# A change to a kernel

A Trainium2 kernel in raw Bass. Each change is traced through the code before it is run; then its result is given, and at the end why.

## The inputs

From the reference program:

~~~python
D_MODEL = 2048
BATCH = 1
SEQ = 256
DEPTH = 1
N_MIXERS = 4
MEM_LEN = 256
RMS_EPS = 1e-6
NEG = -1e30
BIG = 1e30
SSD_EXPAND = 2
SSD_D_INNER = SSD_EXPAND * D_MODEL
SSD_HEAD_DIM = 64
SSD_N_HEADS = SSD_D_INNER // SSD_HEAD_DIM
SSD_N_GROUPS = 8
SSD_HPG = SSD_N_HEADS // SSD_N_GROUPS
SSD_D_STATE = 128
SSD_CONV = 4
SSD_CHUNK = 128
SSD_CONV_DIM = SSD_D_INNER + 2 * SSD_N_GROUPS * SSD_D_STATE
SSD_IN_DIM = SSD_D_INNER + SSD_CONV_DIM + SSD_N_HEADS
NSA_HEAD_DIM = 128
NSA_N_HEADS = D_MODEL // NSA_HEAD_DIM
NSA_KV_GROUPS = 4
NSA_HPG = NSA_N_HEADS // NSA_KV_GROUPS
NSA_KV_DIM = NSA_KV_GROUPS * NSA_HEAD_DIM
NSA_CMP_BLOCK = 32
NSA_CMP_STRIDE = 16
NSA_CMP_HIDDEN = 256
NSA_SLC_BLOCK = 64
NSA_TOPK = 16
NSA_N_LOCAL = 2
NSA_WINDOW = 512
NSA_Q_BLOCK = 64
NSA_WIN_Q_BLOCK = 128
NSA_IN_DIM = NSA_N_HEADS * NSA_HEAD_DIM + 6 * NSA_KV_DIM + 3 * NSA_N_HEADS
SGU_CHUNK = 128
SGU_WIDTH = 2 * D_MODEL
SGU_GROUPS = 8
SGU_GROUP_DIM = SGU_WIDTH // SGU_GROUPS
XA_HEADS = 4
def setup_inputs(seed=0):
    out = dict(first_inputs(seed))
    for name, value in second_inputs(seed + 1).items():
        if name != "x":
            out[name + "_2"] = value
    return out
def setup_inputs(seed=0):
    import zlib
    import numpy as np
    out = dict(_drawn_inputs(seed))
    spreads = {}
    factors = {'ffn_conv_b': 3.42,
     'kv_norm_g_2': 8.0,
     'fgate_b_2': 64.0,
     'norm1_g_2': 5.354,
     'norm2_g_2': 8.0,
     'conv_b_2': 8.0,
     'final_g_2': 7.958}
    for name, (base, spread) in spreads.items():
        noise = np.random.default_rng([zlib.crc32(name.encode()), seed]).standard_normal(out[name].shape)
        drawn = base * np.exp(spread * noise) if base else spread * noise
        out[name] = __import__('jax').numpy.asarray(drawn.astype(out[name].dtype))
    for name, factor in factors.items():
        out[name] = (out[name] * factor).astype(out[name].dtype)
    return out
~~~

## The kernel

This version passes the check below. Parts that the changes do not touch are left out, as marked.

~~~python
from contextlib import ExitStack
import numpy as np
import concourse.bass as bass
from concourse import mybir
F32 = mybir.dt.float32
F32R = mybir.dt.float32r
ALU = mybir.AluOpType
ACT = mybir.ActivationFunctionType
AX_X = mybir.AxisListType.X
P = 128
L = 256
TT = L // P
D = 2048
KC = D // P
BLK = 512
NB = D // BLK
# ... lines 17 to 19 left out
GROUPS, HPG, HD, NST = 8, 8, 64, 128
HEADS = GROUPS * HPG
DI = HEADS * HD
XS_COL, B_COL, C_COL, DT_COL = DI, 2 * DI, 2 * DI + GROUPS * NST, 2 * DI + 2 * GROUPS * NST
CONV_CH = (DI + 2 * GROUPS * NST) // P
SSD_TAPS = 4
# ... lines 26 to 28 left out
FC = F // P
FB = F // BLK
FFN_TAPS = 3
# ... lines 32 to 62 left out
U_SSD = 0
BCD = 2 * NST + HEADS
U_WOUT = U_SSD + 3 * GROUPS
# ... lines 66 to 76 left out
E_DT, E_BC, E_Z = 1, 2, 3
# ... lines 78 to 84 left out
X_WOUT = 0
# ... lines 86 to 89 left out
N_X, N_Y, N_P1, N_H1, N_MEM, N_P2, N_H2, N_P3, N_1, N_CKV, N_2, N_FIN = range(12)
# ... lines 91 to 110 left out
def _in2_banks():
# ... lines 112 to 120 left out
        use[name, i] = (b, n[b])
        n[b] += 1
# ... lines 123 to 129 stand in the diff
_at = [0] * 4
for _name, _uses in T_PLAN:
    TB[_name] = tuple(_at)
# ... lines 133 to 135 left out
        self.eng, self.sem, self.n, self.reg, self.per = eng, sem, 0, None, 0
# ... lines 137 to 145 left out
        self.reg, self.per, self.start = reg, per, self.n
# ... lines 147 to 150 left out
def program(nc, I, out):
    with ExitStack() as ctx:
        def sb(name, shape, dt=F32):
            return ctx.enter_context(nc.sbuf_tensor(name, shape, dt))
        def sem(name):
            return ctx.enter_context(nc.semaphore(name))
        hT = sb("hT", [P, KC, 2, L], F32R)
        hT_hi, hT_lo = hT[:, :, 0, :], hT[:, :, 1, :]
# ... lines 159 to 161 left out
        big = sb("big", [P, FC * L])
# ... lines 163 to 171 left out
        stat = sb("stat", [P, 48])
        bigc = big[:, :].rearrange("p (c t) -> p c t", t=L)
# ... lines 174 to 176 left out
        xn_big = big[:, 0:TT * D].rearrange("p (a n) -> p a n", a=TT)
        tmp_big = big[:, TT * D:2 * TT * D].rearrange("p (a n) -> p a n", a=TT)
# ... lines 179 to 181 left out
        ssq_parts = sb("ssq_parts", [P, TT * NB])
        half = sb("half", [P, 2])
        mx = sb("mx", [P, 4])
        den = sb("den", [P, 4])
        rden = sb("rden", [P, 4])
        idle = sb("idle", [P, 14])
        rows = tmp_big[:, 0, 0:NROWT * P].rearrange("p (r f) -> p r f", f=P)
        ssd_m = x[:, 0:8 * L].rearrange("p (h t) -> p h t", t=L)
        xdt = x[:, 2048:3072].rearrange("p (a n) -> p a n", a=TT)
        yg = x[:, 3072:4096].rearrange("p (a n) -> p a n", a=TT)
        zs = big[:, 8192:9216].rearrange("p (a n) -> p a n", a=TT)
# ... lines 193 to 198 stand in the diff
        dt = vb[:, 0:128].rearrange("p (a h) -> p a h", a=TT)
        da = vb[:, 128:256].rearrange("p (a h) -> p a h", a=TT)
# ... lines 201 to 207 left out
        acsT = big[0:HEADS, 6400:6656]
        ssd_diag = big[:, 6656:6912].rearrange("p (a t) -> p a t", a=TT)
        sp_tmp = [big[:, 5376 + 128 * k:5376 + 128 * (k + 1)] for k in range(8)]
# ... lines 211 to 257 left out
        T = [ctx.enter_context(nc.psum_tensor(f"T{k}", [P, BLK], F32)) for k in range(4)]
        T2 = [t[:, :].rearrange(bank2, t=L) for t in T]
# ... lines 260 to 269 left out
        quad_used = sem("quad_used")
        proj_evac = sem("proj_evac")
        tf = [sem(f"t{b}_full") for b in range(4)]
        te = [sem(f"t{b}_empty") for b in range(4)]
        xs_hi, xs_lo = sem("xs_hi"), sem("xs_lo")
# ... lines 275 to 286 left out
        acs_landed, diff_made, diff_ready = sem("acs_landed"), sem("diff_made"), sem("diff_ready")
# ... lines 288 to 293 stand in the diff
        x_back, gain_landed, x_new, x_spilled = sem("x_back"), sem("gain_landed"), sem("x_new"), sem("x_spilled")
# ... lines 295 to 311 left out
        def quad(buf, j, n):
# ... lines 313 to 318 stand in the diff
            return g * 3 + TB["ssd"][1]
        def t1_back(g):
            return g * 3 + (TB["ssd"][1] + 1)
        def t1_off(g):
            return g * 3 + (TB["ssd"][1] + 2)
        def col(name, k):
            return cols[:, bass.ds(k + COLS[name][0], 1)]
        def landed(unit):
            return 16 * (unit + 1 - (unit > U_ODD))
        def chunk(a, k):
            return a[:, bass.ds(k, 1), :].rearrange("p c t -> p (c t)")
        def keys(tt, causal=True):
# ... lines 331 to 341 left out
        def xa_full(engine, b, use):
            engine.wait_ge(tf[b], TB["xa"][b] + use + 1)
        def xa_taken(engine, b, use):
            engine.wait_ge(te[b], TB["xa"][b] + use + 1)
# ... lines 346 to 360 left out
        def in2_full(engine, name, i):
            b, n = IN2_USE[name, i]
            engine.wait_ge(tf[b], TB["in2"][b] + n + 1)
        def in2_taken(engine, name, i):
            b, n = IN2_USE[name, i]
            engine.wait_ge(te[b], TB["in2"][b] + n + 1)
# ... lines 367 to 374 left out
        def acc_landed(engine, k, unit, tt, nb):
            if tt == TT - 1 and nb == NB - 1:
                engine.wait_ge(quad_used, 4 * unit)
# ... lines 378 to 388 left out
        FFN = {1: (U_UP1, E_UP1, TB["up1"], "ffn_conv_w", "ffn_conv_b"),
# ... lines 390 to 408 left out
        def _(sp):
            def load_up(q, w, c0, n, first=False, js=range(4)):
                for j in js:
                    if not first:
                        sp.wait_ge(lo_ready, q - 3 + j)
                    sp.dma_start(quad(raw, j, n), w[:, 4 * j:4 * j + 4, bass.ds(c0, n)]).then_inc(raw_landed[j], 16)
# ... lines 415 to 484 left out
        def _(pool):
            nc.gpsimd.memset(ident[:, :], 0.0).then_inc(pool_own, 1)
            nc.gpsimd.memset(ones[:, :], 1.0).then_inc(pool_own, 1)
            nc.gpsimd.memset(half[:, :], -0.5).then_inc(pool_own, 1)
# ... lines 489 to 497 left out
            def inverse_root(n, tiles=range(TT)):
                for tt in tiles:
                    r = rstd(n)[:, tt:tt + 1]
                    pool.wait_ge(ms_done, nth(n, tt))
                    nc.gpsimd.tensor_tensor(r, ssq(n)[:, tt:tt + 1], half[:, 0:1], ALU.pow).then_inc(rstd_done, 1)
            summed = Chain(pool, pool_sums)
            def branch_root(post, scale=None):
# ... lines 505 to 512 left out
                nc.gpsimd.tensor_scalar(s1, s1, 1.0 / D, EPS, ALU.mult, ALU.add).then_inc(ms_done, 1)
# ... lines 514 to 525 left out
            def exponents(g):
                pool.dma_start(ssd_m, bass.AP(acsT_d.tensor, g * (HPG * L), [[0, P], [L, HPG], [1, L]]))\
                    .then_inc(acs_landed, 16)
                pool.wait_ge(acs_landed, g * 16 + 16)
                for c in range(TT):
                    e = ssd_m[:, :, c * P:(c + 1) * P]
                    at_s = acs[:, c, bass.ds(g * HPG, HPG)].unsqueeze(2).broadcast_to([P, HPG, P])
                    ins = nc.gpsimd.tensor_tensor(e, e, at_s, ALU.subtract)
                ins.then_inc(diff_made, 1)
# ... lines 535 to 547 stand in the diff
                for k, half_ in enumerate(mem_cols[tt]):
                    pool.dma_start(half_, I["mem"][0, tt * P:(tt + 1) * P, k * 1024:(k + 1) * 1024]).then_inc(mem_landed[tt], 16)
            inverse_root(N_P1, (0,))
            branch_root(N_P1, rstd(N_Y))
            inverse_root(N_H1)
# ... lines 553 to 567 left out
            for b in range(4):
                pool.wait_ge(tf[b], TB[N_1][b] + 1)
# ... lines 570 to 584 left out
            pool.dma_start(skew, bass.AP(line_d.tensor, P + 1, [[1, P], [BLK, AH], [1, L]])).then_inc(skew_landed, 16)
# ... lines 586 to 605 left out
            pool.dma_start(cum_rows, bass.AP(cum_d.tensor, 0, [[0, P], [L, BH], [1, L]])).then_inc(cum_landed, 16)
# ... lines 607 to 621 left out
        def _(act):
            def hi(q, land, j, n=4 * BLK, land_sem=None, first=False):
                act.wait_ge(land_sem or raw_landed[j], land)
                if not first:
                    act.wait_ge(quad_used, q - 3 + j)
                dst, src = (w_hi[:, j, :], raw[:, j, :]) if n == 4 * BLK else (quad(w_hi, j, n), quad(raw, j, n))
                nc.scalar.activation(dst, src, ACT.Copy).then_inc(hi_ready, 1)
# ... lines 629 to 634 left out
            def evac(q, pair, dst, norm, n=BLK, func=ACT.Copy, c0=0):
                act.wait_ge(rstd_done, nth(norm, TT - 1))
                act.wait_ge(quad_used, q + 4)
# ... lines 638 to 642 left out
            def h_hi(n, tt, gain, k0, quads=None, banks=range(4)):
                for b in banks:
                    if quads is not None:
                        act.wait_ge(quad_used, quads + b)
                    bank, full, _, uses = h_bank(n, tt, b)
                    act.wait_ge(full, uses + 1)
                    for c in range(4):
                        k = 4 * b + c
                        ins = nc.scalar.activation(hT_hi[:, k, tt * P:(tt + 1) * P], bank[:, c * P:(c + 1) * P], ACT.Copy,
                                                   scale=col(gain, k0 + k))
                    ins.then_inc(h_hi_done, 1)
            def down_first(name, ready, js=range(4)):
                unit, _, _, src = DOWN[name]
                act.wait_ge(quad_used, 4 * unit - 3)
                for j in js:
                    ready(j)
                    nc.scalar.activation(hT_hi[:, j, :], src[:, j, :], ACT.Copy).then_inc(xs_hi, 1)
            def down_rest(name):
                unit, _, n, src = DOWN[name]
                with nc.scalar.Fori(0, n - 1) as i:
# ... lines 663 to 668 stand in the diff
                if nb == NB - 1:
                    ins.then_inc(sq_done, 1)
# ... lines 671 to 680 left out
            def after_down(unit, post, n, k, gain, k0, scratch=xn_big):
# ... lines 682 to 688 left out
                act.wait_ge(quad_used, 4 * unit - 1)
# ... lines 690 to 692 left out
                act.wait_ge(quad_used, 4 * unit)
# ... lines 694 to 713 left out
            tb = TB["ssd"]
            tb = TB["ssd"]
# ... lines 716 to 722 left out
                nc.scalar.activation(sp_tmp[2], sp_tmp[2], ACT.Exp).then_inc(exp_done, 1)
# ... lines 724 to 735 stand in the diff
                for f in range(2):
                    ins = nc.scalar.activation(dst[:, f, :], PB[2 * pair + f][:, L:2 * L], ACT.Copy)
                ins.then_inc(ssd_low, 1)
            def group(g, prev, nxt):
                q = g * 12 + 4 * U_SSD
                land = lambda k: g * 48 + landed(U_SSD + k)
                def hi_next(j):
                    if nxt:
                        hi_bc(g + 1, j)
                    else:
                        hi(4 * U_WOUT, landed(U_WOUT), j)
                if prev:
# ... lines 748 to 772 left out
                else:
                    act.wait_ge(tf[0], tb[0] + 1)
                for k in range(2):
                    c = g + (32 + 8 * k)
                    ins = nc.scalar.activation(bc[:, k, :], u_bc[:, k, :] if prev else T2[0][:, k, :], ACT.Identity, bias=col("ssd_conv_b", c),
                                               scale=col("ssd_conv_w", c + (SSD_TAPS - 1) * CONV_CH))
                ins.then_inc(bc_tap, 1)
                hi(q + 8, land(2), 2)
                if prev:
                    act.wait_ge(bc_tapped, g)
# ... lines 783 to 790 stand in the diff
                act.wait_ge(xs_scaled, g + 1)
                for k in range(4):
                    c = g * 4 + k
                    ins = nc.scalar.activation(xc[:, k, :], u_xs[:, k, :], ACT.Identity, bias=col("ssd_conv_b", c),
                                               scale=col("ssd_conv_w", c + (SSD_TAPS - 1) * CONV_CH))
                ins.then_inc(xs_tap, 1)
                if nxt:
# ... lines 798 to 804 stand in the diff
                act.wait_ge(xs_tapped, g + 1)
                nc.scalar.activation(big[:, 9216:10240], big[:, 9216:10240], ACT.Silu).then_inc(xc_ready, 1)
# ... lines 807 to 810 left out
            group(0, False, True)
# ... lines 812 to 820 stand in the diff
                    h_hi(N_MEM, tt, "norm_mem", 0, 4 * U_XQ + 1, (b,))
# ... lines 822 to 852 left out
            def prob_out(h):
                b = h % 2
                xa_full(act, b, 2 + h // 2)
                nc.scalar.activation(probT[h], T[b][:, :], ACT.Copy).then_inc(te[b], 1)
# ... lines 857 to 873 left out
            def ffn(n, norm, down_name):
                unit, _, tb, cw, cb = FFN[n]
                m0 = (n - 1) * FB
                u0 = (n - 1) * (2 * FB - 1)
                def conv(i, dst, src, c0, tap):
                    for k in range(4):
                        c = i * 4 + k
                        ins = nc.scalar.activation(dst(c, k), src(k), ACT.Identity, bias=col(cb, c + c0),
                                                   scale=col(cw, c + (c0 + (FFN_TAPS - 1) * 2 * FC)))
                    ins.then_inc(tap, 1)
                def low_out(q, banks, dst):
                    act.wait_ge(quad_used, q + 4)
# ... lines 886 to 905 left out
                def pair(i, first=False, last=False):
# ... lines 907 to 922 left out
                    if last:
                        down_first(down_name, lambda j: act.wait_ge(ffn_mul, m0 + 1))
# ... lines 925 to 947 left out
            def unit_low(k, a):
# ... lines 949 to 952 left out
                act.wait_ge(quad_used, 4 * (U_IN2 + k) + 2 * a + 2)
# ... lines 954 to 962 left out
            def in2_copy(name, i, dst, src, func=ACT.Copy, scale=1.0):
                in2_full(act, name, i)
                nc.scalar.activation(dst, src, func, scale=scale).then_inc(te[in2_bank(name, i)], 1)
# ... lines 966 to 1016 left out
            nc.scalar.activation(tmp_big[:, 1, s], tmp_big[:, 1, s], ACT.Copy, scale=rstd(N_FIN)[:, 1:2]).then_inc(scaled_out, 1)
# ... lines 1018 to 1020 left out
        def _(pe):
            def bank_free(b, uses):
                if not isinstance(uses, int) or uses:
                    pe.wait_ge(te[b], uses)
            def up(q, pair, n, evac_before, after=None, norm=None, inside={}, entry=False):
# ... lines 1026 to 1054 left out
                for j in range(4):
                    if by_quad:
                        split(0, j)
                    if entry and j == 0:
# ... lines 1059 to 1061 left out
                        products(0, (1,)).then_inc(quad_used, 1)
# ... lines 1063 to 1068 left out
                    ins.then_inc(quad_used, 1)
# ... lines 1070 to 1073 left out
            def down(name, plan, then=None):
# ... lines 1075 to 1083 left out
                def operands(q, xq, j):
                    pe.wait_ge(xs_lo, xq + j + 1)
                    pe.wait_ge(lo_ready, q + j + 1)
                def first_unit_in_parts(q, xq):
                    for part, (tt, banks, free, hooks) in enumerate(plan):
                        free()
                        for j in range(4):
# ... lines 1091 to 1093 left out
                            if part == len(plan) - 1:
                                ins.then_inc(quad_used, 1)
                            if j in hooks:
                                hooks[j]()
                def first_unit(q, xq, last):
                    for tt in range(TT):
                        for part, (banks, free, hooks) in enumerate(plan[tt]):
                            free()
                            for j in range(LAST_QUADS[tt] if last else 4):
# ... lines 1103 to 1105 left out
                                if tt == 1 and part == len(plan[tt]) - 1:
                                    ins.then_inc(quad_used, 1)
# ... lines 1108 to 1113 left out
                def last_unit(q, xq):
                    for tt in range(TT):
                        for j in range(LAST_QUADS[tt]):
# ... lines 1117 to 1119 left out
                            if tt == 1:
                                ins.then_inc(quad_used, 1)
# ... lines 1122 to 1126 left out
                def by_bank(q, xq, tt, first):
# ... lines 1128 to 1131 left out
                    for nb in range(NB):
                        end = tt == TT - 1 and nb == NB - 1
                        for j in quads:
                            ins = tile(j, tt, first, True, (nb,))
                            if j == 3:
                                ins.then_inc(quad_used if end else bank_done, 1)
# ... lines 1138 to 1141 left out
                else:
                    first_unit_in_parts(4 * unit, xi)
                    with nc.tensor.Fori(0, n - 2) as i:
                        for j in range(4):
                            operands(i * 4 + 4 * (unit + 1), i * 4 + (xi + 4), j)
                            tile(j, 0, False, False)
                            tile(j, 1, False, False).then_inc(quad_used, 1)
# ... lines 1149 to 1180 left out
            def turn_block(b0, uses, stage):
                for b in range(2):
                    bank_free(b0 + b, uses[b])
                    for c in range(2):
                        for tt in range(TT):
                            ins = nc.tensor.transpose(T2[b0 + b][:, c, tt * P:(tt + 1) * P],
                                                      stage[:, tt, (2 * b + c) * P:(2 * b + c + 1) * P], ident[:, :])
                    ins.then_inc(tf[b0 + b], 1)
# ... lines 1189 to 1208 left out
            tb = TB["ssd"]
            def cumulative_sums():
                pe.wait_ge(da_ready, 1)
                bank_free(2, TB["dt"][2])
                for c in range(TT):
                    nc.tensor.matmul(T[2][:, c * HEADS:(c + 1) * HEADS], triu[:, :], da[:, c, :], start=True, stop=True)
                nc.tensor.matmul(T[2][:, TT * HEADS:(TT + 1) * HEADS], ones[:, :], da[:, 0, :], start=True, stop=True)
                for c in range(TT):
                    ins = nc.tensor.matmul(T[2][:, L + c * P:L + (c + 1) * P], ones[:, :], ssd_diag[:, c, :], start=True, stop=True)
                ins.then_inc(tf[2], 1)
                bank_free(3, TB["dt"][3])
                for c in range(TT):
                    ins = nc.tensor.matmul(T[3][0:HEADS, c * P:(c + 1) * P], da[:, c, :], triu[:, :], start=True, stop=True)
                ins.then_inc(tf[3], 1)
            def turn_bc0():
                pe.wait_ge(proj_evac, E_BC)
                bank_free(0, tb[0])
                for k in range(2):
                    for tt in range(TT):
                        ins = nc.tensor.transpose(T2[0][:, k, tt * P:(tt + 1) * P], u_bc0[:, tt, k * NST:(k + 1) * NST], ident[:, :])
                ins.then_inc(tf[0], 1)
            def half_unit(q, js, views, pair, after):
                k = 0
                for j in js:
                    wh, wl = views(j)
                    pe.wait_ge(lo_ready, q + j + 1)
                    for c in range(KC // len(js)):
                        both = hT[:, k, :, :].rearrange("p a t -> p (a t)")
                        for f in range(2):
                            s = slice(f * P, (f + 1) * P)
                            nc.tensor.matmul(PB[2 * pair + f][:, :], wh[:, c, s], both, start=(k == 0), stop=False)
                        for f in range(2):
                            s = slice(f * P, (f + 1) * P)
                            ins = nc.tensor.matmul(PB[2 * pair + f][:, 0:L], wl[:, c, s], hT_hi[:, k, :], start=False, stop=(k == KC - 1))
                        k += 1
                    ins.then_inc(quad_used, 1)
                    if j in after:
                        after[j]()
# ... lines 1247 to 1251 left out
            def back_xs(g):
                pe.wait_ge(xc_ready, g + 1)
                for tt in range(TT):
                    bank_free(tt, (t0_back, t1_back)[tt](g))
# ... lines 1256 to 1258 left out
            def off_diagonal(g):
                pe.wait_ge(bd_ready, g + 1)
                bank_free(1, t1_off(g))
                nc.tensor.matmul(T[1][:, :], cb_off, bd, start=True, stop=True).then_inc(tf[1], 1)
            def diagonal(g):
# ... lines 1264 to 1270 stand in the diff
                            ins = nc.tensor.matmul(T[2 + c][rows_, h * HD:(h + 1) * HD], ssd_m[:, h, c * P + r * HD:c * P + (r + 1) * HD],
                                                   xdt[:, c, h * HD:(h + 1) * HD], start=True, stop=True)
                    ins.then_inc(tf[2 + c], 1)
# ... lines 1274 to 1282 stand in the diff
                if prev:
                    pe.wait_ge(xs_joined[1], g)
                    half_unit(q, range(4), lambda j: (quad(w_hi, j, 2 * NST), quad(w_lo, j, 2 * NST)), 0, {1: late(back_xs)})
# ... lines 1286 to 1291 left out
                both_wide = lambda j: (wide(w_hi, j), wide(w_lo, j))
                half_unit(q + 4, (0, 1), both_wide, 1, {0: late(scan)} if prev else {0: turn_other_rows})
                if prev:
# ... lines 1295 to 1301 stand in the diff
            with nc.tensor.Fori(1, GROUPS - 1) as g:
                group(g, True)
            last = GROUPS - 1
            group(last, True)
            def tile_one(b):
                return lambda: bank_free(b, TB[N_H1][b])
            z_out = lambda: pe.wait_ge(proj_evac, E_Z + GROUPS - 1)
# ... lines 1309 to 1315 stand in the diff
                    ins = nc.tensor.transpose(o[:, c:c + P], p[:, tt, s * P:(s + 1) * P], ident[:, :])
# ... lines 1317 to 1324 left out
            def xa_turn(use, evacuated, stage):
                pe.wait_ge(proj_evac, evacuated)
                turn_block(0, [TB["xa"][b] + use for b in range(2)], stage)
# ... lines 1328 to 1363 left out
            def up_turned(q, banks, free, after={}, uses=None):
                for j in range(4):
# ... lines 1366 to 1378 left out
                    ins.then_inc(quad_used, 1)
                    if j in after:
                        after[j]()
            def ffn(n, norm, down_name, done, then):
                unit, e0, tb, _, _ = FFN[n]
# ... lines 1384 to 1535 left out
            for k, (kind, half_, _) in enumerate(IN2_UNITS):
                hooks = {j: lambda f=4 * k + j: attention(f) for j in range(4)}
                q = 4 * (U_IN2 + k)
                if k in HALVES:
                    for a in range(2):
# ... lines 1541 to 1546 left out
                        half_unit(q, (2 * a, 2 * a + 1), lambda j: (wide(w_hi, j), wide(w_lo, j)), a, hooks)
# ... lines 1548 to 1551 left out
            def late(n):
                return lambda: mix_weighted(MIX - LATE + n)
            down("wo2", [(0, (0, 1), lambda: pe.wait_ge(proj_evac, E_BV), {2: late(0), 3: late(1)}),
                         (0, (2, 3), lambda: pe.wait_ge(proj_evac, E_BV + 1), {0: late(2), 1: late(3)}),
                         (1, range(NB), lambda: banks_free(N_2), {})], N_2)
            ffn(2, N_2, "dn2", "end", None)
        @block.vector
        def _(dve):
            own = Chain(dve, dve_own)
            V = nc.vector
            marks = iter(range(1, idle.shape[1]))
            def signal(semaphore):
                k = next(marks)
                V.memset(idle[:, k:k + 1], 0.0).then_inc(semaphore, 1)
            def lo(q, j, n=4 * BLK):
                dve.wait_ge(hi_ready, q + j + 1)
                dst, src, h = (w_lo[:, j, :], raw[:, j, :], w_hi[:, j, :]) if n == 4 * BLK else \
                    (quad(w_lo, j, n), quad(raw, j, n), quad(w_hi, j, n))
                V.tensor_tensor(dst, src, h.bitcast(F32), ALU.subtract).then_inc(lo_ready, 1)
            def lo_unit(unit, n=4 * BLK, js=range(4)):
                for j in js:
                    lo(4 * unit, j, n)
            def mean(n, tt, width):
                s = ssq(n)[:, tt:tt + 1]
                V.tensor_scalar(s, s, 1.0 / width, EPS, ALU.mult, ALU.add).then_inc(ms_done, 1)
# ... lines 1577 to 1583 left out
            def h_lo(n, tt, gain, k0, banks=range(4)):
                for b in banks:
                    bank, _, empty, _ = h_bank(n, tt, b)
                    dve.wait_ge(h_hi_done, split_count(n, tt, b))
                    for c in range(4):
                        k = 4 * b + c
                        s = slice(tt * P, (tt + 1) * P)
                        ins = V.scalar_tensor_tensor(hT_lo[:, k, s], bank[:, c * P:(c + 1) * P], col(gain, k0 + k),
                                                     hT_hi[:, k, s].bitcast(F32), ALU.mult, ALU.subtract)
                    ins.then_inc(empty, 1)
            def down_first(name, js=range(4)):
                _, xi, _, src = DOWN[name]
# ... lines 1596 to 1601 stand in the diff
                    for j in range(4):
                        lo(i * 4 + 4 * (unit + 1), j)
                        dve.wait_ge(xs_hi, i * 4 + (xi + 4 + j + 1))
                        V.tensor_tensor(hT_lo[:, j, :], chunk(src, i * 4 + (4 + j)), hT_hi[:, j, :].bitcast(F32), ALU.subtract)\
                            .then_inc(xs_lo, 1)
            def branch_mean(post, tt, scale):
                s1 = ssq(post)[:, tt:tt + 1]
                bank_sums(post, tt)
                if scale is not None:
                    own(V.tensor_tensor(s1, s1, scale[:, tt:tt + 1], ALU.mult))
                    own(V.tensor_tensor(s1, s1, scale[:, tt:tt + 1], ALU.mult))
                mean(post, tt, D)
            def branch_scaled(post, tt, k, banks):
                dve.wait_ge(gain_landed, 16 * k)
                marks = []
# ... lines 1617 to 1624 left out
            def branch_added(post, tt, scale, marks, third=None):
# ... lines 1626 to 1629 left out
                for nb in range(NB):
                    s = slice(nb * BLK, (nb + 1) * BLK)
                    dve.wait_ge(dve_own, marks[nb])
                    V.scalar_tensor_tensor(xt[:, tt, s], tmp_big[:, tt, s], r1, xt[:, tt, s], ALU.mult, ALU.add).then_inc(x_new, 1)
                    if third is not None and nb == 2:
                        third()
            def product_added(tt, k, unit, src, third=None):
                for nb in range(NB):
                    s = slice(nb * BLK, (nb + 1) * BLK)
                    acc_landed(dve, k, unit, tt, nb)
                    V.tensor_tensor(xt[:, tt, s], acc[tt][nb][:, :], src[:, tt, s], ALU.add).then_inc(x_new, 1)
                    if third is not None and nb == 2:
                        third()
            def after_down(unit, k, post, scale, n, gain, k0):
# ... lines 1644 to 1650 left out
                marks = scaled(0, range(NB))
# ... lines 1652 to 1656 left out
                marks = scaled(1, (0,))
# ... lines 1658 to 1692 left out
            def other_cols():
                dve.wait_ge(tf[2], TB["params"][2] + 1)
                V.tensor_copy(cols[:, FIRST_ROWS:P], T[2][:, FIRST_ROWS:P]).then_inc(te[2], 1)
                for b in range(2):
                    dve.wait_ge(tf[b], TB["params"][b] + 1)
# ... lines 1698 to 1700 left out
                dve.wait_ge(te[1], TB["params"][1] + 1)
# ... lines 1702 to 1715 left out
            def sums():
                dve.wait_ge(tf[2], TB["dt"][2] + 1)
# ... lines 1718 to 1722 left out
                dve.wait_ge(tf[3], TB["dt"][3] + 1)
# ... lines 1724 to 1727 left out
            tb = TB["ssd"]
# ... lines 1729 to 1745 left out
            def bc_taps(g, prev):
# ... lines 1747 to 1753 left out
                ins.then_inc(bc_tapped if prev else te[0], 1)
# ... lines 1755 to 1762 left out
            def cb_out(g):
                dve.wait_ge(tf[1], t1_cb(g) + 1)
                V.tensor_tensor(cbm, T2[1][:, :, 0:P], triu[:, :].unsqueeze(1).broadcast_to([P, TT, P]), ALU.mult)
# ... lines 1766 to 1772 left out
                ins.then_inc(m_ready, 1)
# ... lines 1774 to 1780 stand in the diff
                    ins.then_inc(te[tt], 1)
                    if tt == 0:
                        dve.wait_ge(te[0], t0_back(g) + 1)
# ... lines 1784 to 1798 stand in the diff
                dve.wait_ge(yg_ready, g + 1)
                for c in range(TT):
# ... lines 1801 to 1806 stand in the diff
                    if nxt:
                        lo(q + 12, j, 2 * NST)
                    else:
                        lo(4 * U_WOUT, j)
                for j in range(4):
                    lo(q + 4, j)
                    if j == 1 and prev:
                        xs_back(g - 1)
                    if not prev:
# ... lines 1816 to 1820 left out
                if prev:
                    bc_out(g)
                lo(q + 8, 0)
                if prev:
                    gather(g - 1)
# ... lines 1826 to 1831 stand in the diff
                bc_taps(g, prev)
                lo(q + 8, 2)
                lo(q + 8, 3)
                xs_out(g)
                cb_out(g)
# ... lines 1837 to 1843 stand in the diff
                    decayed(g)
                lo_next(3)
            group(0, False, True)
            with V.Fori(0, GROUPS - 2) as i:
                own.enter(i, 8)
                group(i + 1, True, True)
            own.leave(GROUPS - 2)
            group(GROUPS - 1, True, False)
            xs_back(GROUPS - 1)
            decayed(GROUPS - 1)
            gather(GROUPS - 1)
            squared(GROUPS - 1)
# ... lines 1856 to 1862 stand in the diff
            def lo_mem(b):
                for tt in range(TT):
                    h_lo(N_MEM, tt, "norm_mem", 0, (b,))
            def mem_means():
                for tt in range(TT):
                    dve.wait_ge(sq_done, sq_count(N_MEM, tt))
                    own(V.tensor_tensor(ssq(N_MEM)[:, tt:tt + 1], ssq_parts[:, TT * tt:TT * tt + 1], ssq_parts[:, TT * tt + 1:TT * tt + 2], ALU.add))
                    mean(N_MEM, tt, D)
            def xa_turned(use, dst, scale):
                for b in range(2):
                    xa_full(dve, b, use)
                    V.tensor_scalar(dst[:, 2 * b:2 * b + 2, :], T2[b], scale, None, ALU.mult).then_inc(te[b], 1)
# ... lines 1875 to 1893 left out
            def largest(h):
                b = 2 + h % 2
                xa_full(dve, b, h // 2)
                V.tensor_reduce(mx[:, 2 * (h % 2):2 * (h % 2) + 2], T2[b], AX_X, ALU.max, negate=True).then_inc(s_max, 1)
# ... lines 1898 to 1919 left out
            def ffn(n, norm, down_name):
                unit, _, tb, cw, cb = FFN[n]
# ... lines 1922 to 1956 left out
                def pair(i, first=False, last=False):
# ... lines 1958 to 1976 left out
                    for f in range(4):
                        dve.wait_ge(te[f], i + (tb[f] + 1))
# ... lines 1979 to 2044 left out
            def odd_out():
                in2_full(dve, "ckvT", 0)
                V.tensor_copy(ckvT, T2[0]).then_inc(te[0], 1)
# ... lines 2048 to 2200 left out
~~~

## The check

Each version is built for the chip and then run in the instruction-level simulator with its race detector on. The run must end, and the outputs must be finite and agree with the reference within bounds. A version can fail by a data race, a semaphore race, a deadlock, NaN or inf, wrong values, a read of memory that it has not written, or a refusal by the build. The simulator fills memory that was never written with NaN and refuses most reads of bytes that still belong to an earlier tile.

## Change 1, to the kernel above

~~~diff
--- before.py
+++ after.py
@@ -123,7 +123,7 @@
     return use, tuple(n)
 IN2_USE, IN2_TOTAL = _in2_banks()
 T_PLAN = [("params0", (0, 0, 1, 0)), (N_X, (2,) * 4), ("params", (1, 1, 1, 0)),
-          ("dt", (0, 0, 1, 1)), ("ssd", (GROUPS + 1, 3 * GROUPS, 2 * GROUPS, 2 * GROUPS)), (N_H1, (1,) * 4),
+          ("dt", (0, 0, 1, 1)), ("ssd", (GROUPS + 1, 3 * GROUPS, GROUPS + 1, GROUPS + 1)), (N_H1, (1,) * 4),
           (N_MEM, (2,) * 4), ("xa", (5, 5, 3, 3)), (N_H2, (1,) * 4), ("up1", (FB,) * 4), (N_1, (1,) * 4), ("in2", IN2_TOTAL),
           (N_2, (1,) * 4), ("up2", (FB,) * 4), ("end", (0,) * 4)]
 TB = {}
@@ -193,6 +193,7 @@
         xc = big[:, 9216:10240].rearrange(bank2, t=L)
         bc = big[:, 10240:10752].rearrange(bank2, t=L)
         bd = big[:, 10752:11264]
+        yt = big[:, 7168:8192]
         u_xs = u[:, 0:1024].rearrange(bank2, t=L)
         u_bc = u[:, 1024:1536].rearrange(bank2, t=L)
         u_bc0 = u[:, 1024:1536].rearrange("p (a n) -> p a n", a=TT)
@@ -288,6 +289,7 @@
         decay_ready, m_ready = sem("decay_ready"), sem("m_ready")
         bc_tap, bc_ready, xs_tap, xc_ready = sem("bc_tap"), sem("bc_ready"), sem("xs_tap"), sem("xc_ready")
         bd_ready, yg_ready = sem("bd_ready"), sem("yg_ready")
+        y_turned, y_moved = sem("y_turned"), sem("y_moved")
         in2_low, in2_joined, in2_diag_ready = sem("in2_low"), [sem(f"in2_joined{a}") for a in range(2)], sem("in2_diag_ready")
         ssd_low, bc_joined, xs_joined = sem("ssd_low"), sem("bc_joined"), [sem(f"xs_joined{a}") for a in range(2)]
         bc_scaled, xs_scaled, bc_tapped, xs_tapped = sem("bc_scaled"), sem("xs_scaled"), sem("bc_tapped"), sem("xs_tapped")
@@ -313,6 +315,10 @@
             return buf[:, j, :].rearrange("p (c n) -> p c n", c=4)[:, :, 0:n]
         def wide(buf, j):
             return buf[:, j, :].rearrange("p (c n) -> p c n", c=8)
+        def y_tokens(a):
+            return a.rearrange("p (a t i) -> p t a i", a=4, t=TT)
+        def as_tokens(a):
+            return a.rearrange("p (t a i) -> p t a i", a=4, t=TT)
         def t0_back(g):
             return g + (TB["ssd"][0] + 1)
         def t1_cb(g):
@@ -535,13 +541,22 @@
                 pool.wait_ge(diff_made, g + 1)
                 nc.gpsimd.tensor_tensor(idle[:, 0:1], half[:, 0:1], half[:, 1:2], ALU.add)
                 nc.gpsimd.tensor_scalar(x[:, 0:2048], x[:, 0:2048], 0.0, None, ALU.min).then_inc(diff_ready, 1)
+            def move_y(g):
+                pool.wait_ge(y_turned, g + 1)
+                for a in range(4):
+                    for b in range(4):
+                        pool.dma_start(bigc[32 * b:32 * (b + 1), bass.ds(g * 4, 4), 64 * a:64 * (a + 1)],
+                                       yt[32 * a:32 * (a + 1), :].rearrange("p (k b e) -> p b k e", k=4, b=4)[:, b])\
+                            .then_inc(y_moved, 16)
+                pool.wait_ge(y_moved, g * 256 + 256)
             exponents(0)
             with nc.gpsimd.Fori(0, GROUPS - 1) as i:
-                pool.wait_ge(tf[3], i * 2 + (TB["ssd"][3] + 1))
+                pool.wait_ge(tf[3], i + (TB["ssd"][3] + 1))
                 nc.gpsimd.tensor_tensor(idle[:, 0:1], half[:, 0:1], half[:, 1:2], ALU.add)
                 exponents(i + 1)
+                move_y(i)
             inverse_root(N_Y)
-            pool.wait_ge(te[3], TB["ssd"][3] + 2 * GROUPS)
+            pool.wait_ge(te[3], TB["ssd"][3] + GROUPS + 1)
             pool.dma_start(xt, tokens(I["x"][0])).then_inc(x_back, 16)
             load_gain(I["norm_post"][0, 0])
             for tt in range(TT):
@@ -663,6 +678,19 @@
                     for j in range(4):
                         hi(i * 4 + 4 * (unit + 1), i * 16 + landed(unit + 1), j)
                         nc.scalar.activation(hT_hi[:, j, :], chunk(src, i * 4 + (4 + j)), ACT.Copy).then_inc(xs_hi, 1)
+            def y_round(j, k):
+                nc.scalar.activation(as_tokens(hT_hi[:, j, :]), y_tokens(chunk(bigc, k)), ACT.Copy, scale=col("ssd_norm_g", k))\
+                    .then_inc(xs_hi, 1)
+            def wout_first():
+                act.wait_ge(quad_used, 4 * U_WOUT - 3)
+                act.wait_ge(y_moved, 256)
+                for j in range(4):
+                    y_round(j, j)
+            def wout_rest():
+                with nc.scalar.Fori(0, DI // P // 4 - 1) as i:
+                    for j in range(4):
+                        hi(i * 4 + 4 * (U_WOUT + 1), i * 16 + landed(U_WOUT + 1), j)
+                        y_round(j, i * 4 + (4 + j))
             def square_bank(n, tt, nb, src, scratch, each=None):
                 k = tt * NB + nb
                 ins = nc.scalar.activation(scratch[:, tt, nb * BLK:(nb + 1) * BLK], src, ACT.Square, accum_out=ssq_parts[:, k:k + 1])
@@ -724,12 +752,13 @@
             def decays(g):
                 act.wait_ge(diff_ready, g + 1)
                 nc.scalar.activation(x[:, 0:2048], x[:, 0:2048], ACT.Exp).then_inc(decay_ready, 1)
-            def y_out(g, after):
+            def last_y_out():
+                act.wait_ge(y_moved, 256 * (GROUPS - 1))
                 for b in range(2):
-                    act.wait_ge(tf[2 + b], after * 2 + tb[2 + b])
+                    act.wait_ge(tf[2 + b], tb[2 + b] + GROUPS + 1)
                     for c in range(2):
-                        k = g * 4 + (2 * b + c)
-                        ins = nc.scalar.activation(chunk(bigc, k), T2[2 + b][:, c, :], ACT.Copy, scale=col("ssd_norm_g", k))
+                        k = (GROUPS - 1) * 4 + (2 * b + c)
+                        ins = nc.scalar.activation(y_tokens(bigc[:, k, :]), as_tokens(T2[2 + b][:, c, :]), ACT.Copy)
                     ins.then_inc(te[2 + b], 1)
             def half_low(q, pair, dst):
                 act.wait_ge(quad_used, q)
@@ -783,8 +812,6 @@
                 else:
                     act.wait_ge(te[0], tb[0] + 1)
                 nc.scalar.activation(big[:, 10240:10752], big[:, 10240:10752], ACT.Silu).then_inc(bc_ready, 1)
-                if prev:
-                    y_out(g - 1, g)
                 hi(q + 8, land(2), 3)
                 half_low(q + 8, 0, u_xs[:, 2:4, :])
                 hi_next(0)
@@ -798,7 +825,7 @@
                     decays(g)
                     hi_next(1)
                 else:
-                    down_first("wout", lambda j: act.wait_ge(te[3], tb[3] + 2))
+                    wout_first()
                     hi_next(1)
                     hi_next(2)
                     decays(g)
@@ -812,9 +839,9 @@
             with nc.scalar.Fori(1, GROUPS - 1) as g:
                 group(g, True, True)
             group(GROUPS - 1, True, False)
-            y_out(GROUPS - 1, GROUPS)
-            act.wait_ge(te[3], tb[3] + 2 * GROUPS)
-            down_rest("wout")
+            last_y_out()
+            act.wait_ge(te[3], tb[3] + GROUPS + 1)
+            wout_rest()
             after_down(U_XQ, N_P1, N_H1, 1, "norm_pre", KC)
             def hi_mem(b):
                 for tt in range(TT):
@@ -1264,7 +1291,7 @@
                 pe.wait_ge(m_ready, g + 1)
                 pe.wait_ge(te[1], t1_back(g) + 1)
                 for c in range(TT):
-                    bank_free(2 + c, g * 2 + tb[2 + c])
+                    bank_free(2 + c, g + tb[2 + c])
                     for h in range(HPG):
                         for r in range(2):
                             rows_ = slice(r * HD, (r + 1) * HD)
@@ -1274,9 +1301,9 @@
             def scan(g):
                 off_diagonal(g)
                 diagonal(g)
-            def turn_y(g):
-                pe.wait_ge(yg_ready, g + 1)
-                turn_block(2, [g * 2 + (tb[2 + b] + 1) for b in range(2)], yg)
+            def turn_last_y():
+                pe.wait_ge(yg_ready, GROUPS)
+                turn_block(2, [tb[2 + b] + GROUPS for b in range(2)], yg)
             def group(g, prev):
                 q = g * 12 + 4 * U_SSD
                 late = (lambda f: lambda: f(g - 1)) if prev else (lambda f: lambda: None)
@@ -1295,7 +1322,7 @@
                     pe.wait_ge(bc_joined, g)
                 else:
                     pe.wait_ge(proj_evac, E_BC)
-                half_unit(q + 4, (2, 3), both_wide, 0, {3: late(turn_y)} if prev else {2: lambda: (cumulative_sums(), turn_bc0())})
+                half_unit(q + 4, (2, 3), both_wide, 0, {} if prev else {2: lambda: (cumulative_sums(), turn_bc0())})
                 pe.wait_ge(xs_joined[0], g + 1)
                 up(q + 8, 1, BLK, None, {0: lambda: cb_products(g)})
             group(0, False)
@@ -1309,7 +1336,7 @@
             down("wout", [(0, (0, 1), lambda: pe.wait_ge(xs_joined[1], GROUPS), {1: lambda: back_xs(last)}),
                           (0, (2,), z_out, {3: lambda: scan(last)}),
                           (1, (0,), tile_one(0), {}),
-                          (0, (3,), z_out, {1: lambda: turn_y(last)}),
+                          (0, (3,), z_out, {1: turn_last_y}),
                           (1, (1, 2, 3), lambda: (tile_one(1)(), tile_one(2)(), tile_one(3)()), {})], N_H1)
             def turn_probs(o, p, causal=True):
                 for s, tt, c in blocks(causal):
@@ -1596,6 +1623,19 @@
                 for j in js:
                     dve.wait_ge(xs_hi, xi + j + 1)
                     V.tensor_tensor(hT_lo[:, j, :], src[:, j, :], hT_hi[:, j, :].bitcast(F32), ALU.subtract).then_inc(xs_lo, 1)
+            def y_rest(j, k):
+                V.scalar_tensor_tensor(as_tokens(hT_lo[:, j, :]), y_tokens(chunk(bigc, k)), col("ssd_norm_g", k),
+                                       as_tokens(hT_hi[:, j, :]).bitcast(F32), ALU.mult, ALU.subtract).then_inc(xs_lo, 1)
+            def wout_first():
+                for j in range(4):
+                    dve.wait_ge(xs_hi, X_WOUT + j + 1)
+                    y_rest(j, j)
+            def wout_rest():
+                with V.Fori(0, DI // P // 4 - 1) as i:
+                    for j in range(4):
+                        lo(i * 4 + 4 * (U_WOUT + 1), j)
+                        dve.wait_ge(xs_hi, i * 4 + (X_WOUT + 4 + j + 1))
+                        y_rest(j, i * 4 + (4 + j))
             def down_rest(name):
                 unit, xi, n, src = DOWN[name]
                 with V.Fori(0, n - 1) as i:
@@ -1774,7 +1814,6 @@
             def xs_back(g):
                 for tt in range(TT):
                     dve.wait_ge(tf[tt], (t0_back, t1_back)[tt](g) + 1)
-                    dve.wait_ge(tf[2 + tt], g * 2 + tb[2 + tt])
                 for tt in range(TT):
                     V.tensor_tensor(heads(xdt[:, tt, :]), heads(T[tt][:, :]), by_head(dt[:, tt, :], g), ALU.mult)
                     ins = V.tensor_tensor(heads(yg[:, tt, :]), heads(T[tt][:, :]), by_head(d_skip, g), ALU.mult)
@@ -1784,15 +1823,15 @@
                         V.tensor_tensor(heads(bd), heads(xdt[:, 0, :]), by_head(dte, g), ALU.mult).then_inc(bd_ready, 1)
             def gather(g):
                 for c in range(TT):
-                    dve.wait_ge(tf[2 + c], g * 2 + (tb[2 + c] + 1))
+                    dve.wait_ge(tf[2 + c], g + (tb[2 + c] + 1))
                     V.tensor_tensor(yg[:, c, :], T[2 + c][:, :], yg[:, c, :], ALU.add).then_inc(te[2 + c], 1)
                 dve.wait_ge(proj_evac, g + E_Z)
-                dve.wait_ge(te[2], g * 2 + (tb[2] + 1))
+                dve.wait_ge(te[2], g + (tb[2] + 1))
                 V.tensor_tensor(yg[:, 0, :], yg[:, 0, :], zs[:, 0, :], ALU.mult)
                 dve.wait_ge(tf[1], t1_off(g) + 1)
                 V.tensor_tensor(heads(bd), heads(T[1][:, :]), by_head(eacs, g), ALU.mult).then_inc(te[1], 1)
                 dve.wait_ge(te[1], t1_off(g) + 1)
-                dve.wait_ge(te[3], g * 2 + (tb[3] + 1))
+                dve.wait_ge(te[3], g + (tb[3] + 1))
                 own(V.tensor_tensor(yg[:, 1, :], yg[:, 1, :], bd, ALU.add))
                 V.tensor_tensor(yg[:, 1, :], yg[:, 1, :], zs[:, 1, :], ALU.mult).then_inc(yg_ready, 1)
             def squared(g):
@@ -1801,6 +1840,12 @@
                     own(V.tensor_tensor_reduce(bd, yg[:, c, :], yg[:, c, :], 1.0, 0.0, ALU.mult, ALU.add,
                                                accum_out=yssq[:, 1, c:c + 1]))
                 own(V.tensor_tensor(yssq[:, 0, :], yssq[:, 0, :], yssq[:, 1, :], ALU.add))
+            def turn_y(g):
+                out = yt.rearrange("p (b t i) -> p t b i", b=16, t=TT)
+                for tt in range(TT):
+                    ins = V.transpose(out[:, tt], yg[:, tt, :].rearrange("p (b i) -> p b i", i=32))
+                ins.then_inc(y_turned, 1)
+                dve.wait_ge(y_turned, g + 1)
             def group(g, prev, nxt):
                 q = g * 12 + 4 * U_SSD
                 def lo_next(j):
@@ -1826,6 +1871,7 @@
                 half_joined(g * 3 + 1, 1, u_xs[:, 0:2, :], xs_joined[0])
                 if prev:
                     squared(g - 1)
+                    turn_y(g - 1)
                 else:
                     sums()
                 lo(q + 8, 1)
@@ -1837,7 +1883,7 @@
                 lo_next(0)
                 xs_taps(g)
                 if not nxt:
-                    down_first("wout")
+                    wout_first()
                 lo_next(1)
                 lo_next(2)
                 if nxt:
@@ -1856,7 +1902,7 @@
             own(V.tensor_copy(ssq(N_Y), yssq[:, 0, :]))
             for tt in range(TT):
                 mean(N_Y, tt, DI)
-            down_rest("wout")
+            wout_rest()
             dve.wait_ge(rstd_done, nth(N_Y, TT - 1))
             dve.wait_ge(x_back, 16)
             after_down(U_XQ, 1, N_P1, rstd(N_Y), N_H1, "norm_pre", KC)
~~~

### Trace

1. Hunks in diff order.
- `T_PLAN`: banks 2 and 3 go from `2 * GROUPS` = 16 uses to `GROUPS + 1` = 9 in "ssd".
- `yt`: new name for `big[:, 7168:8192]`.
- Semaphores: `y_turned`, `y_moved`.
- Views: `y_tokens`, `as_tokens`.
- Pool: `move_y`, called at the end of each trip; the waits on `tf[3]`, `te[3]` are recounted.
- ACT: `y_round`, `wout_first`, `wout_rest`; `y_out` becomes `last_y_out`; the call inside the group goes.
- PE: `bank_free(2 + c, g + ...)`, `turn_last_y`, the hook `late(turn_y)` removed.
- DVE: `y_rest`, `wout_first`, `wout_rest`; `xs_back` loses its wait on `tf[2 + tt]`; `gather` recounted; `turn_y` added after `squared(g - 1)`.

2. Bank counts, 2 and 3. `diagonal(g)` waits te >= g + tb and fills once; `gather(g)` waits tf >= g + tb + 1 and empties once. For g=0: 0, 1; g=3: 3, 4; g=7: 7, 8. `turn_last_y` frees at tb + 8 and fills to tb + 9; `last_y_out` waits `tb[2 + b] + GROUPS + 1` = tb + 9 and empties to tb + 9. The pool's final te[3] wait is tb + 9. The total of 9 agrees with the plan.

3. Layout. `turn_y` transposes 32x32 blocks: yt[32a+e, (B, t, i)] = yg at token 128t+32a+i, channel 32B+e. `move_y` splits the free dim as (k b e) with e = 64 = (t i), so B = 4k+b. Partition 32b+e of chunk 4g+k receives channel 128k+32b+e, at columns 64a+32t+i. `y_tokens` reads (a t i) as t, a, i, and `as_tokens` writes (t a i) in the same order. Token 128t+32a+i lands in its proper place. The last group gets the same layout from `last_y_out`. Values agree.

4. Gain. Formerly `y_out` scaled by `ssd_norm_g`; now `y_round` scales and `y_rest` computes y*gain - hi with the same column. `last_y_out` applies no scale, so the gain is applied once everywhere.

5. Operand legality. The DMAs touch SBUF only, with partitions in dim 0 as the Trainium skill's DMA page demands. Each is [32, 4, 64]. The DVE transpose is SBUF to SBUF with both dims multiples of 32, the form the skill's DMA page lists. `y_rest` has at most three free dims. No illegal operand shows.

6. Overlap of `yt` with chunks. Chunk k covers 256k to 256k+255; `yt` is chunks 28 to 31. `move_y(6)` writes chunks 24 to 27, ending at 7168, so no move lands on `yt`. `last_y_out` overwrites `yt` only after `y_moved >= 256 * 7` = 1792, which is all seven moves (i = 0 to 6). Other names in 6912:8192 may lie in lines left out; that is not decided here.

7. Completion counts. Each move adds 16 DMAs x 16 = 256; the pool waits `g * 256 + 256` before the next trip, so 256 cannot be met by a mixture. ACT's first-quad wait of 256 covers chunks 0 to 3; 1792 covers 4 to 27 before `wout_rest`. DVE reads after `xs_hi`, behind ACT. These close.

8. Removed wait in `xs_back`. It covered `xdt` read by `diagonal(g-1)` and `yg` read by the old PE turn. `xs_back(g)` now runs after `gather(g-1)` on DVE, which waited for both tf counts of `diagonal(g-1)`, and after `turn_y(g-1)`, which waits `y_turned` at its end. Both hazards close.

9. Deadlock. Pool trip 0: tf[3] of diagonal(0), exponents(1), then `y_turned >= 1` from DVE group(1). Before that transpose DVE group(1) needs gather(0), thus diagonal(0), whose inputs come from exponents(0). Nothing there needs trip 1 of the pool. A middle trip, i=3, is the same one up: `turn_y(3)` needs diagonal(3) and exponents(3), issued in trip 2. The last, i=6, needs `turn_y(6)` in group(7). No cycle.

10. Reuse of `yt`. It has one slot. `turn_y(1)` in DVE group(2) writes it while `move_y(0)` has read it by DMA. What orders those reads before the write? The only waits on `y_moved` are the pool's own, ACT's `wout_first` and ACT's `last_y_out`; the semaphore is new, so no unchanged line can name it. `turn_y` holds only `dve.wait_ge(y_turned, g + 1)`, after its own transposes.

11. An indirect order through the pool must then be tested. Trip 0 runs `exponents(1)` and then `move_y(0)`. The next thing the pool signals after `move_y(0)` is in trip 1: `exponents(2)`, whose `diff_ready` reaches 3. ACT's `decays(2)` consumes that, and DVE meets it through `decayed(2)`, near the end of DVE group(2). `turn_y(1)` stands earlier, right after `squared(1)` and before `lo(q + 8, 1)`.

12. What does come before `turn_y(1)`: `gather(1)` waits for `diagonal(1)`, which needs `m_ready` 2, hence decays(1), hence `exponents(1)`. That was signalled before `move_y(0)` was issued. The chain is one trip short. ACT's `decays(2)` also follows its wait on `xs_scaled`, late in group 2, and there is no printed step by which DVE depends on it before the transpose.

13. Could the pool's wait on tf[3] order it? No: that makes the pool wait for PE, not DVE for the pool. The same gap recurs for `turn_y(g+1)` against `move_y(g)`, g = 0 to 5; the last write over `yt`, by ACT, is the only one guarded. The Trainium skill's DMA page gives the full completion count as the ordering available, and DVE does not obtain it before that transpose, directly or through another engine.

14. Weighing. Counts, layout, gain and progress close. The fault is an unordered write after read on `big[:, 7168:8192]`: DVE's transpose of group 1 against sixteen pool DMAs still allowed to read group 0. In time the moves would probably be finished, so values would often be right, but a detector that goes by ordering should flag it first. The less certain risks are hidden occupants of the `yt` columns and limits of the transpose operand. The forecast is a data race.

Verdict before the run: it fails with a data race (chance of passing: 13 in 100).

### Result

The version was refused by the build.

~~~text
AssertionError: scalar_tensor_tensor: in0 lowers to [[11264, 128], [32, 2], [64, 4], [1, 32]], which has 3 free dimensions of more than one element; the compiler back end takes at most two besides the partition dimension (contiguous dimensions merge: slice or rearrange the operand so that they do, or issue one scalar_tensor_tensor per outer index) (the compiler back end: "ScalarTensorTensor instruction requires 2D or 3D inputs")
  line 1897, in _: group(GROUPS - 1, True, False)
  line 1886, in group: wout_first()
  line 1632, in wout_first: y_rest(j, j)
  line 1627, in y_rest: V.scalar_tensor_tensor(as_tokens(hT_lo[:, j, :]), y_tokens(chunk(bigc, k)), col("ssd_norm_g", k),
~~~

## Trying a fix

The message rejects `in0` of `y_rest`: dims `[32, 2], [64, 4], [1, 32]` after partition dim `[11264, 128]`. They are `t`, `a` and `i` of `y_tokens(chunk(bigc, k))`; steps 32, 64, 1 merge nowhere, making three free dims where `scalar_tensor_tensor` takes two. The change set this off by putting the reordering into `y_rest`. Step 5 counted the three dims but called them legal.

The repair must keep the token order yet drop one dim. One instruction per `t` leaves `in0` as [64, 4], [1, 32]; the `as_tokens` operands become 128 contiguous elements. The last instruction signals `xs_lo`. `wout_first` and `wout_rest` both call it.

Steps 10 to 13 hold too: `turn_y(g)` may overwrite `yt` before `move_y(g - 1)` has read it. DVE must first wait for `y_moved` at `g * 256`.

~~~diff
--- before.py
+++ after.py
@@ -1625,6 +1625,10 @@
                     V.tensor_tensor(hT_lo[:, j, :], src[:, j, :], hT_hi[:, j, :].bitcast(F32), ALU.subtract).then_inc(xs_lo, 1)
             def y_rest(j, k):
-                V.scalar_tensor_tensor(as_tokens(hT_lo[:, j, :]), y_tokens(chunk(bigc, k)), col("ssd_norm_g", k),
-                                       as_tokens(hT_hi[:, j, :]).bitcast(F32), ALU.mult, ALU.subtract).then_inc(xs_lo, 1)
+                for tt in range(TT):
+                    s = slice(tt * P, (tt + 1) * P)
+                    ins = V.scalar_tensor_tensor(hT_lo[:, j, s].rearrange("p (a i) -> p a i", a=4), y_tokens(chunk(bigc, k))[:, tt],
+                                                 col("ssd_norm_g", k), hT_hi[:, j, s].bitcast(F32).rearrange("p (a i) -> p a i", a=4),
+                                                 ALU.mult, ALU.subtract)
+                ins.then_inc(xs_lo, 1)
             def wout_first():
                 for j in range(4):
@@ -1842,4 +1846,5 @@
                 own(V.tensor_tensor(yssq[:, 0, :], yssq[:, 0, :], yssq[:, 1, :], ALU.add))
             def turn_y(g):
+                dve.wait_ge(y_moved, g * 256)
                 out = yt.rearrange("p (b t i) -> p t b i", b=16, t=TT)
                 for tt in range(TT):
~~~

Each `scalar_tensor_tensor` now has at most two free dims, and `xs_lo` still rises once per chunk. The new wait asks 0 for group 0 and 1536 for group 6, counts that moves 0 to 5 supply; `move_y(g - 1)` needs only the preceding `y_turned`, so no cycle forms. Later `y_moved` increments follow the next `y_turned`, hence the wait. Remaining risks are a left-out user of the `yt` columns and an ordering formerly supplied by `y_out`. A pass is likelier than not. Chance of passing: 72 in 100.

The patched version passed the check.

The build accepts `y_rest`, and the whole patched version passes in the simulator; it was not run on a chip. The patch cures the refusal for the check. No run tested the `y_moved` wait alone; it holds back `turn_y(g)` until the previous moves land. It could also stand before the call in `group`. The forecast's "needs only the preceding `y_turned`" is incomplete: in the pool the wait on `tf[3]` comes first, then `exponents(g)` with its waits on `acs_landed` and `diff_made`.

## Why change 1 failed

Two free dimensions besides the partition is this instruction's limit, and it comes from the message. Before the change the DVE formed the rest with `V.tensor_tensor` on whole contiguous chunks, so no operand was a permuted view.

The trace's ordering rule is separate: an overwrite needs the earlier DMA's reads finished. Formerly PE turned y into PSUM, guarded by `te` and `tf`. The refused version was not run, so its race was not observed.

On a chip. The build refuses this version, so no program exists and nothing reaches a chip.

The trace in hindsight. Step 5 went wrong. It closed with "`y_rest` has at most three free dims. No illegal operand shows." The count was right, but the step assumed that three are allowed for `scalar_tensor_tensor` and cited nothing for it. Writing out the steps of `y_tokens` would have shown that nothing merges, and that was the place to ask for this instruction's limit.

Steps 10 to 13 found that the DVE's transpose into `yt` was not ordered after the pool's moves. By the printed code the finding holds. The patched version adds a wait for it, though no run tested the code without that wait. Step 14 ranked the race first, although a build refusal precedes any race.

To carry over. When a change feeds a rearranged view to `scalar_tensor_tensor`, write out each operand's [step, count] list, merge what is contiguous, and check that at most two free dimensions remain before looking at ordering.
